# A change to a kernel

A Trainium2 kernel in raw Bass. Each change is traced through the code before it is run; then its result is given, and at the end why.

## The inputs

From the reference program:

~~~python
D_MODEL = 1024
BATCH = 1
SEQ = 512
DEPTH = 2
N_MIXERS = 2
N_A = (DEPTH + 1) // 2
N_B = DEPTH // 2
HG_EXPAND = 128
HG_HEADS = D_MODEL // 128
HG_FDIM = HG_HEADS * HG_EXPAND
HG_VDIM = D_MODEL // HG_HEADS
HG_CHUNK = 64
FOX_HEAD_DIM = 64
FOX_HEADS = D_MODEL // FOX_HEAD_DIM
FOX_BLOCK = 128
D_FF = 4 * D_MODEL
N_MOD = 6
EPS = 1e-6
kernel_name = "hybrid_hgrn2_fox_adaln_block"
_drawn_inputs = setup_inputs
def setup_inputs(seed: int = 0) -> dict:
    key = jax.random.key(seed)
    ks = jax.random.split(key, 20)
    D, F = D_MODEL, HG_FDIM
    nrm = jax.random.normal
    return {
        "x": nrm(ks[0], (BATCH, SEQ, D), jnp.float32),
        "c": nrm(ks[1], (BATCH, D), jnp.float32),
        "w_mod": nrm(ks[2], (DEPTH, D, N_MOD * D), jnp.float32) * (0.5 * D ** -0.5),
        "b_mod": nrm(ks[3], (DEPTH, N_MOD * D), jnp.float32) * 0.02,
        "norm1_w": 1.0 + 0.05 * nrm(ks[4], (DEPTH, D), jnp.float32),
        "norm2_w": 1.0 + 0.05 * nrm(ks[5], (DEPTH, D), jnp.float32),
        "hg_w_in": nrm(ks[6], (N_A, D, 2 * F + 2 * D), jnp.float32) * D ** -0.5,
        "hg_w_out": nrm(ks[7], (N_A, D, D), jnp.float32) * D ** -0.5,
        "hg_lb": 0.5 * nrm(ks[8], (DEPTH + 1, F), jnp.float32),
        "hg_gn_w": 1.0 + 0.05 * nrm(ks[9], (N_A, HG_VDIM), jnp.float32),
        "fox_w_in": nrm(ks[10], (N_B, D, 4 * D + FOX_HEADS), jnp.float32) * D ** -0.5,
        "fox_b_f": jax.random.uniform(ks[11], (N_B, FOX_HEADS), jnp.float32, 1.0, 4.0),
        "fox_qn_w": 1.0 + 0.05 * nrm(ks[12], (N_B, FOX_HEAD_DIM), jnp.float32),
        "fox_kn_w": 1.0 + 0.05 * nrm(ks[13], (N_B, FOX_HEAD_DIM), jnp.float32),
        "fox_w_out": nrm(ks[14], (N_B, D, D), jnp.float32) * D ** -0.5,
        "mlp_w1": nrm(ks[15], (DEPTH, D, D_FF), jnp.float32) * D ** -0.5,
        "mlp_w2": nrm(ks[16], (DEPTH, D_FF, D), jnp.float32) * D_FF ** -0.5,
        "final_w": 1.0 + 0.05 * nrm(ks[17], (D,), jnp.float32),
    }
def setup_inputs(seed=0):
    import zlib
    import numpy as np
    out = dict(_drawn_inputs(seed))
    spreads = {}
    factors = {'norm1_w': 3.949,
     'hg_lb': 8.0,
     'hg_gn_w': 4.854,
     'fox_qn_w': 21.494,
     'fox_kn_w': 8.0,
     'norm2_w': 4.5}
    for name, (base, spread) in spreads.items():
        noise = np.random.default_rng([zlib.crc32(name.encode()), seed]).standard_normal(out[name].shape)
        drawn = base * np.exp(spread * noise) if base else spread * noise
        out[name] = __import__('jax').numpy.asarray(drawn.astype(out[name].dtype))
    for name, factor in factors.items():
        out[name] = (out[name] * factor).astype(out[name].dtype)
    return out
~~~

## The kernel

This version passes the check below. Parts that the changes do not touch are left out, as marked.

~~~python
import numpy as np
import concourse.bass as bass
import concourse.mybir as mybir
from concourse.alu_op_type import AluOpType as ALU
from contextlib import ExitStack
F32 = mybir.dt.float32
F32R = mybir.dt.float32r
BF16 = mybir.dt.bfloat16
U8 = mybir.dt.uint8
ACT = mybir.ActivationFunctionType
AX = mybir.AxisListType
P = 128
T = 512
TT = T // P
D = 1024
KT = D // P
EPS = 1e-6
HEADS = 16
DH = 64
GROUPS = 4
GH = 2
FH = 4
GW = D // GROUPS
FF = 4 * D
HALF = FF // 2 // P
Q_IN, Q_OUT, Q_MLP = 0, 8, 10
LAYER_QUADS = 26
QUADS = 2 * LAYER_QUADS
C_N1, C_N2, C_FIN, C_LB, C_GN, C_QN, C_KN, C_BF, C_BMOD = 0, 16, 32, 40, 64, 65, 66, 67, 68
C_ALL = C_BMOD + 96
SH1, SC1, G1, SH2, SC2, G2 = (8 * i for i in range(6))
MASKED = 8
SPLITS = 10
def build(nc, x_t, c_row, stream, mod_rows, w_forget, params, out_t):
    keep = ExitStack()
    with keep:
        def sem(name):
            return keep.enter_context(nc.semaphore(name))
        def sb(name, shape, dt, ctx=keep):
            return ctx.enter_context(nc.sbuf_tensor(name, shape, dt))
# ... lines 41 to 44 left out
        par = sb("par", [P, C_ALL], F32)
        mod = sb("mod", [P, 96], F32)
        gain = sb("gain", [P, 4 * KT], F32)
        small = sb("small", [P, 64], F32)
        dots = sb("dots", [P, 4], F32)
        qkw = sb("qkw", [P, 1], F32)
        ident = sb("ident", [P, P], F32)
        identb = sb("identb", [P, P], BF16)
        causal = sb("causal", [P, P], BF16)
        mhalf = sb("mhalf", [P, 32], F32)
        ssq = sb("ssq", [P, 64], F32)
        rst = sb("rst", [P, 64], F32)
        den = sb("den", [P, 64], F32)
        meand = sb("meand", [P, 2], F32)
        scr = [sb(f"scr{i}", [P, T], F32) for i in range(2)]
        sqb = sb("sqb", [P, T], F32)
        acc = sb("acc", [P, T], F32)
        layer0 = ExitStack()
        mring = sb("mring", [P, 2, D], F32, layer0)
        cb = sb("cb", [P, D], F32, layer0)
        masks = sb("masks", [P, MASKED, P], U8, layer0)
        lbc = sb("lbc", [P, 6 * KT], F32, layer0)
        hg = ExitStack()
        h0 = [sb(n, [P, KT, T], F32R, hg) for n in ("h0hi", "h0lo")]
        head0 = ExitStack()
        modf = sb("modf", [P, 2 * KT, D], F32, head0)
        head0.close()
        hq, hk, hf = (sb(n, [P, 2 * GH, T], F32, hg) for n in ("hq", "hk", "hf"))
        hv = sb("hv", [P, TT, T], F32, hg)
        hgate = sb("hgate", [P, GH, T], F32, hg)
# ... lines 75 to 101 left out
        fscr = nc.dram_tensor("negf", [HEADS, T], F32).ap()
        ps = [keep.enter_context(nc.psum_tensor(f"bank{i}", [P, T], F32)) for i in range(8)]
        raw_in = [sem(f"raw_in{i}") for i in range(4)]
        w_hi, w_lo = sem("w_hi"), sem("w_lo")
        pe_blk = sem("pe_blk")
        x_in = [sem(f"x_in{i}") for i in range(2)]
        par_in, wf_in, c_in = (sem(n) for n in ("par_in", "wf_in", "c_in"))
        modf_in = [sem(f"modf_in{i}") for i in range(KT)]
        mod_in = [sem(f"mod_in{i}") for i in range(2)]
        mod_used = sem("mod_used")
        mod_set = sem("mod_set")
        consts = sem("consts")
        masked = sem("masked")
        cact = sem("cact")
        scale_mul, scale_sum = sem("scale_mul"), sem("scale_sum")
        dv = sem("dv")
        gp = sem("gp")
        ac = sem("ac")
        lb_mx, lb_ex = sem("lb_mx"), sem("lb_ex")
        x_sq, x_upd = sem("x_sq"), sem("x_upd")
        x_acc = sem("x_acc")
        pe_half = sem("pe_half")
        n_sum, n_var, n_rst, n_bc = (sem(n) for n in ("n_sum", "n_var", "n_rst", "n_bc"))
        h_t, h_hi, h_lo = (sem(n) for n in ("h_t", "h_hi", "h_lo"))
        ev_q, ev_f, ev_v, ev_g = (sem(n) for n in ("ev_q", "ev_f", "ev_v", "ev_g"))
        kf = sem("kf")
        lvl, sel, qup, kup, kread = (sem(n) for n in ("lvl", "sel", "qup", "kup", "kread"))
# ... lines 129 to 142 left out
        ot_tr = sem("ot_tr")
        fy_t, fy_hi, fy_lo = (sem(n) for n in ("fy_t", "fy_hi", "fy_lo"))
        out_t_ready, out_done = sem("out_t_ready"), sem("out_done")
        SHARED = 3
        TH = T // 2
        NORM0_BANKS = ps[2:4]
        OUT_UPD, MLP_UPD, LAST_UPD = 12, 8, 10
        UPD_AT = [0, 12, 20, 30, 42, 50]
        SQ_AT = {1: 8, 2: 20, 3: 30, 4: 42}
        ADD_AT = {1: 7, 2: 16, 3: 23, 4: 32}
        SUMS_BANK = {1: (0, 6), 2: (2, 3), 3: (0, 6), 4: (2, 3)}
        SPREAD_BANK = {1: (4, 5), 2: (2, 3), 3: (4, 5), 4: (2, 3)}
        def from_w_out(n):
            return n in (1, 3)
        def part(th):
            return slice(TH * th, TH * th + TH)
        def norm_at(n, th):
            return 2 * n + th
        def h_at(n, th, k):
            return KT + 2 * KT * (n - 1) + KT * th + k + 1
        def squares_at(n, th):
            return SQ_AT[n] + ((8, 12) if from_w_out(n) else (8, 10))[th]
        def adds_at(n, th):
            return ADD_AT[n] + ((6, 9) if from_w_out(n) else (6, 7))[th]
# ... lines 167 to 169 left out
        UNITS = FH * TT
        full = [[i] for i in range(10)] + [[10, 11], [12, 13], [14, 15]]
        HALVES = [full] * (GROUPS - 1) + [[[0], [1], [2], [3]] + [[]] * 9]
        ENDS = [[[i // 2 for i in slot if i % 2] for slot in step] for step in HALVES]
        FHALVES = [[[u] for u in range(UNITS)]] * (GROUPS - 1) + [[[0], [1], [2], [], [3]] + [[]] * (UNITS - 5)]
        FENDS = [[[i // 2 for i in slot if i % 2] for slot in step] for step in FHALVES]
        TURN_ORDER = [[(0, 0), (1, 0), (0, 1), (1, 1)]] + [[(0, 0), (0, 1), (1, 0), (1, 1)]] * (GROUPS - 1)
        TURN_AT = {2: (0, 1, 1), 10: (1, 0, 0), 12: (1, 0, 1), 14: (1, 1, 0)}
        def unit(u):
            return u // (2 * TT), u // 2 % TT, u % 2
        def turns_done(s, f, w):
            return 4 * s + TURN_ORDER[s].index((f, w)) + 1
# ... lines 182 to 194 left out
        EARLY = KT - KT // GROUPS
        HPIECES = [0, 0, 0, 0, 2, 2, 2, 2, 2, 2, 4, 4, 4]
        FPIECES = [0, 0, 0, 2, 0, 2, 1, 2, 1, 1, 1, 1, 1, 1, 1, 2]
        V, S, G, PE = nc.vector, nc.scalar, nc.gpsimd, nc.tensor
# ... lines 199 to 202 left out
        def cols(t, i):
            return t[:, P * i:P * (i + 1)]
# ... lines 205 to 209 left out
        block = keep.enter_context(nc.Block())
        @block.sync
        def _(sp):
            sp.dma_start(cb[:, :], c_row.partition_broadcast(P)).then_inc(c_in, 16)
            sp.dma_start(par[:, :], params).then_inc(par_in, 16)
            for i in range(2):
                sp.dma_start(x[:, 4 * i:4 * i + 4, :], x_t[:, 4 * i:4 * i + 4, :]).then_inc(x_in[i], 16)
            def first_rows(k):
                rows = mod_rows[0:2 * KT].rearrange("(h m) p k -> p h m k", h=2)
                sp.dma_start(modf[:, :, :].rearrange("p (h m) k -> p h m k", h=2)[:, :, k, :],
                             rows[:, :, k, :]).then_inc(modf_in[k], 16)
            def weight(quad, j):
                sp.dma_start(raw[:, j, :], stream[bass.ds(quad * 4 + j, 1)].rearrange("b p n -> (b p) n")
                             ).then_inc(raw_in[j], 16)
            def modulation(m, s):
                sp.wait_ge(mod_used, m - 1)
                sp.dma_start(mring[:, s, :], mod_rows[bass.ds(m + 16, 1)].rearrange("b p n -> (b p) n")
                             ).then_inc(mod_in[s], 16)
            first_rows(0)
            first_rows(1)
            for j in range(4):
                weight(0, j)
            for k in range(2, KT):
                first_rows(k)
            for j in range(4):
                sp.wait_ge(w_lo, j + 1)
                weight(1, j)
                if j < 2:
                    sp.dma_start(mring[:, j, :], mod_rows[16 + j]).then_inc(mod_in[j], 16)
                else:
                    modulation(j, j % 2)
# ... lines 241 to 262 left out
        def _(act):
# ... lines 264 to 272 left out
            def square(n, upd, i, add, t, cols_, dst):
                act.wait_ge(x_upd, upd)
                act.wait_ge(x_acc, add)
                S.activation(dst[:, cols_], x[:, t, cols_], ACT.Square).then_inc(x_sq, 1)
            def square_half(n, th, t):
                r, full_ = (0, 4) if from_w_out(n) else (2, 6)
                upd = UPD_AT[r + 3 * (n > 2)] + full_ + (KT - full_) * th + t - full_ + 1
                add = ADD_AT[n] + full_ - 1 + (KT - full_ - 1) * th + t - full_
                square(n, upd, 0, add, t, part(th), sqb)
            act.wait_ge(c_in, 16)
            S.activation(cb[:, :], cb[:, :], ACT.Silu).then_inc(cact, 1)
            act.wait_ge(lb_mx, 1)
            S.activation(lbc[:, 24:48], lbc[:, 0:24], ACT.Exp).then_inc(lb_ex, 1)
            for k in range(KT):
                if k % 4 == 0:
                    act.wait_ge(x_in[k // 4], 16)
                if k >= 2:
                    act.wait_ge(x_acc, k - 1)
                S.activation((sqb, scr[0])[k % 2][:, :], x[:, k, :], ACT.Square).then_inc(x_sq, 1)
            for j in range(4):
                act.wait_ge(raw_in[j], 16)
                S.activation(whi[:, j, :], raw[:, j, :], ACT.Copy).then_inc(w_hi, 1)
            for k in range(KT):
                act.wait_ge(h_t, k + 1)
                S.activation(h0[0][:, k, :], scr[k % 2][:, :], ACT.Identity,
                             bias=mod[:, SH1 + k:SH1 + k + 1]).then_inc(h_hi, 1)
                if SHARED <= k + 1 < KT:
                    m = KT + k + 1
                    act.wait_ge(scale_mul, k + 2 - SHARED)
                    S.activation(modf[:, m, :], modf[:, m, :], ACT.Copy,
                                 accum_out=mod[:, m:m + 1]).then_inc(scale_sum, 1)
            def hg_dense(s, b):
                n = 6 + 8 * s + b
                g, j = s + 1, b % 2
                at = 2 * (g % 2) + j
                act.wait_ge(pe_blk, n + 1)
                if s < 0 and b < 6:
                    hi_ahead(n // 4, n % 4)
                if b < 2:
                    S.activation(hgate[:, j, :], ps[6 + j][:, :], ACT.Silu).then_inc(ev_g, 1)
                elif b < 4:
                    if g >= 2:
                        act.wait_ge(y_t, 2 * (g - 2) + 2)
                    S.activation(hq[:, at, :], ps[4 + j][:, :], ACT.Silu).then_inc(ev_q, 1)
                elif b < 6:
                    S.activation(hf[:, at, :], ps[6 + j][:, :], ACT.Sigmoid)
                    S.activation(hk[:, at, :], ps[6 + j][:, :], ACT.Sigmoid, scale=-1.0).then_inc(ev_f, 1)
                elif b == 7:
                    for i in range(2):
                        S.activation(hv[:, 2 * i:2 * i + 2, GW * (g % 2):GW * (g % 2) + GW],
                                     ps[(4 if g else 2) + i][:, :].rearrange("p (t v) -> p t v", v=GW), ACT.Copy).then_inc(ev_v, 1)
                if s >= 0 or b >= 6:
                    hi_ahead(n // 4, n % 4)
# ... lines 326 to 412 left out
            L = LAYER_QUADS
# ... lines 414 to 493 left out
        def _(pool):
# ... lines 495 to 502 left out
            G.tensor_copy(identb[:, :], ident[:, :]).then_inc(gp, 1)
            G.memset(causal[:, :], 0.0).then_inc(gp, 1)
            pool.wait_ge(gp, 5)
            G.affine_select(out=causal[:, :], in_=causal[:, :], compare_op=ALU.is_ge, fill=-3e38,
                            base=0, pattern=[[-1, P]], channel_multiplier=1).then_inc(gp, 1)
            pool.wait_ge(gp, 6)
            G.memset(dots[:, 0:1], 0.0).then_inc(consts, 1)
            n = 6
            for lv in range(MASKED):
                pool.wait_ge(gp, n)
                if lv:
                    m = 1 << (lv - 1)
                    nb = P // (2 * m)
                    v = scr[1][:, 0:P].rearrange("p (b h m) -> p b h m", h=2, m=m)
                    G.memset(v[:, :, 0, :], 0.0)
                    G.memset(v[:, :, 1, :], 1.0).then_inc(gp, 1)
                    pool.wait_ge(gp, n + 1)
                    G.affine_select(out=v[:, :, 1, :], in_=v[:, :, 1, :], compare_op=ALU.is_ge, fill=0.0,
                                    base=0, pattern=[[-2 * m, nb], [0, m]], channel_multiplier=1).then_inc(gp, 1)
                    pool.wait_ge(gp, n + 2)
                    G.affine_select(out=v[:, :, 1, :], in_=v[:, :, 1, :], compare_op=ALU.is_gt, fill=0.0,
                                    base=m, pattern=[[2 * m, nb], [0, m]], channel_multiplier=-1).then_inc(gp, 1)
                    pool.wait_ge(gp, n + 3)
                    G.tensor_copy(masks[:, lv, :], scr[1][:, 0:P]).then_inc(gp, 1)
                    n += 4
            pool.wait_ge(gp, n)
            G.memset(scr[1][:, 0:1], 0.0).then_inc(masked, 1)
            def lo(quad_plus, j):
                pool.wait_ge(w_hi, quad_plus * 4 + j + 1)
                G.tensor_tensor(wlo[:, j, :], raw[:, j, :], whi[:, j, :].bitcast(F32), ALU.subtract).then_inc(w_lo, 1)
            def root(ready, ready_at, n, done, at=0):
                pool.wait_ge(ready, ready_at)
                G.tensor_tensor(rst[:, at:at + n], ssq[:, at:at + n], mhalf[:, 0:n], ALU.pow).then_inc(done, 1)
            root(n_var, 1, TT, n_rst)
            for j in range(4):
                lo(0, j)
            pool.wait_ge(cact, 1)
            for k in range(SHARED, KT):
                pool.wait_ge(modf_in[k], 16)
                G.tensor_tensor(modf[:, KT + k, :], modf[:, KT + k, :], cb[:, :], ALU.mult).then_inc(scale_mul, 1)
            for s in range(GROUPS):
                p0 = 2 * (s % 2)
# ... lines 545 to 574 left out
        def _(pe):
            def split(quad, j):
                pe.wait_ge(w_hi, quad * 4 + j + 1)
                pe.wait_ge(w_lo, quad * 4 + j + 1)
            def product(out, w, k, hh, first, last):
                wh, wl = whi[:, w, P * k:P * k + P], wlo[:, w, P * k:P * k + P]
                PE.matmul(out, wh, hh[0], start=first, stop=False)
                PE.matmul(out, wh, hh[1], start=False, stop=False)
                return PE.matmul(out, wl, hh[0], start=False, stop=last)
            def feature_block(quad, j, bank, h, k0=0, first=True, last=True):
                split(quad, j)
                for k in range(KT):
                    mm = product(ps[bank][:, :], j, k, [h[0][:, k0 + k, :], h[1][:, k0 + k, :]],
                                 first and k == 0, last and k == KT - 1)
                mm.then_inc(pe_blk, 1)
# ... lines 590 to 595 left out
                    if between is not None and k in between:
                        between[k]()
                return mm
            def norm_0():
                sums, spread = NORM0_BANKS
                pe.wait_ge(x_acc, KT - 1)
                for t in range(TT):
                    PE.matmul(sums[:, t:t + 1], cols(acc, t), meand[:, 0:1], start=t == 0, stop=False,
                              skip_group_check=True)
                pe.wait_ge(x_sq, KT)
                for t in range(TT):
                    mm = PE.matmul(sums[:, t:t + 1], cols(scr[0], t), meand[:, 0:1], start=False, stop=True,
                                   skip_group_check=True)
                mm.then_inc(n_sum, 1)
                pe.wait_ge(n_rst, 1)
                for t in range(TT):
                    mm = PE.matmul(cols(spread, t), rst[:, t:t + 1].broadcast_to([P, P]), ident[:, :],
                                   start=True, stop=True)
                mm.then_inc(n_bc, 1)
            def sums(n, th):
                bank = ps[SUMS_BANK[n][th]]
                pe.wait_ge(x_acc, adds_at(n, th))
                pe.wait_ge(x_sq, squares_at(n, th))
                for i in range(2):
                    PE.matmul(bank[:, i:i + 1], cols(acc, 2 * th + i), meand[:, 0:1], start=i == 0, stop=False,
                              skip_group_check=True)
                for i in range(2):
                    mm = PE.matmul(bank[:, i:i + 1], cols(sqb, 2 * th + i), meand[:, 0:1], start=False, stop=True,
                                   skip_group_check=True)
                mm.then_inc(n_sum, 1)
# ... lines 626 to 632 left out
                                   start=True, stop=True)
                mm.then_inc(n_bc, 1)
            pe.wait_ge(consts, 1)
            norm_0()
            def half_feature(n, half, bank, h, between=None):
                if half == 0:
                    split(n // 4, n % 4)
                for k in range(4 * half, 4 * half + 4):
                    mm = product(ps[bank][:, :], n % 4, k, [h[0][:, k, :], h[1][:, k, :]], k == 0, k == KT - 1)
                    if between is not None and k == 4 * half + 1:
                        between()
                if half:
                    mm.then_inc(pe_blk, 1)
# ... lines 646 to 674 left out
                    half_feature(n, half, (6, 4, 6)[b // 2] + j, h0)
                else:
                    quarter_token(n, i - 12, 4 if g else 2, h0)
            def together(jobs, h, ready):
                for k in range(KT):
                    pe.wait_ge(h_lo, ready + k + 1)
                    for quad, j, bank in jobs:
                        if k == 0:
                            split(quad, j)
                        mm = product(ps[bank][:, :], j, k, [h[0][:, k, :], h[1][:, k, :]], k == 0, k == KT - 1)
                        if k == KT - 1:
                            mm.then_inc(pe_blk, 1)
            together([(0, j, 4 + j) for j in range(4)], h0, 0)
            for i in range(12, 16):
                hg_half(-1, i)
            def hg_core(s, slot):
# ... lines 691 to 830 left out
            L = LAYER_QUADS
# ... lines 832 to 982 left out
        def _(dve):
            chain = [0]
            def link(ins):
                chain[0] += 1
                ins.then_inc(dv, 1)
                dve.wait_ge(dv, chain[0])
            def eps_var(bank_cols, n, at=0):
                return V.tensor_scalar(ssq[:, at:at + n], bank_cols, EPS, None, ALU.add)
            def t_of_0(k):
                if k >= 2:
                    dve.wait_ge(h_lo, k - 1)
                V.scalar_tensor_tensor(out=scr[k % 2][:, :], in0=x[:, k, :], scalar=gain[:, k:k + 1],
                                       in1=NORM0_BANKS[1][:, :], op0=ALU.mult, op1=ALU.mult).then_inc(h_t, 1)
            def lower_0(k):
                dve.wait_ge(h_hi, k + 1)
                V.scalar_tensor_tensor(out=h0[1][:, k, :], in0=scr[k % 2][:, :],
                                       scalar=mod[:, SH1 + k:SH1 + k + 1],
                                       in1=h0[0][:, k, :].bitcast(F32), op0=ALU.add,
                                       op1=ALU.subtract).then_inc(h_lo, 1)
            def variance(n, th):
                dve.wait_ge(n_sum, norm_at(n, th))
                eps_var(ps[SUMS_BANK[n][th]][:, 0:2], 2, 2 * th).then_inc(n_var, 1)
            def normed_tokens(n, th, first, end, h, shift):
                if first == 0:
# ... lines 1007 to 1029 left out
            def lower(quad, j):
                dve.wait_ge(w_hi, quad * 4 + j + 1)
                V.tensor_tensor(wlo[:, j, :], raw[:, j, :], whi[:, j, :].bitcast(F32), ALU.subtract).then_inc(w_lo, 1)
# ... lines 1033 to 1054 left out
            link(V.reciprocal(small[:, 16:24], small[:, 8:16]))
            V.tensor_tensor(lbc[:, 0:8], lbc[:, 24:32], small[:, 16:24], ALU.mult)
            link(V.tensor_tensor(lbc[:, 8:16], small[:, 0:8], small[:, 16:24], ALU.mult))
            def first_dots(k):
                dve.wait_ge(modf_in[k], 16)
                for m in (k, KT + k) if k < SHARED else (k,):
                    ins = V.tensor_tensor_reduce(out=modf[:, m, :], in0=modf[:, m, :], in1=cb[:, :], scale=1.0,
                                                 scalar=0.0, op0=ALU.mult, op1=ALU.add, accum_out=mod[:, m:m + 1])
                link(ins)
                if k >= SHARED:
                    dve.wait_ge(scale_sum, k + 1 - SHARED)
                for m in (k, KT + k):
                    ins = V.tensor_tensor(mod[:, m:m + 1], mod[:, m:m + 1], par[:, C_BMOD + m:C_BMOD + m + 1], ALU.add)
                link(ins)
                link(V.scalar_tensor_tensor(out=gain[:, k:k + 1], in0=mod[:, SC1 + k:SC1 + k + 1], scalar=1.0,
                                            in1=par[:, C_N1 + k:C_N1 + k + 1], op0=ALU.add, op1=ALU.mult))
            link(V.memset(acc[:, :], 0.0))
            for k in range(KT - 1):
                dve.wait_ge(x_sq, k + 1)
                if k:
                    dve.wait_ge(x_acc, k)
                V.tensor_tensor(acc[:, :], acc[:, :], (sqb, scr[0])[k % 2][:, :], ALU.add).then_inc(x_acc, 1)
            dve.wait_ge(cact, 1)
            first_dots(0)
            dve.wait_ge(n_sum, 1)
            eps_var(NORM0_BANKS[0][:, 0:TT], TT).then_inc(n_var, 1)
            first_dots(1)
            dve.wait_ge(n_bc, 1)
            dve.wait_ge(masked, 1)
            t_of_0(0)
            for k in range(KT):
                if k + 1 < KT:
                    if k:
                        first_dots(k + 1)
                    t_of_0(k + 1)
                lower_0(k)
            def hg_dense(s, b):
                n, g, j = 6 + 8 * s + b, s + 1, b % 2
                if b in (4, 5):
                    at = 2 * (g % 2) + j
                    dve.wait_ge(ev_f, 2 * g + j + 1)
                    c = 2 * g + j
                    V.tensor_scalar(hf[:, at, :], hf[:, at, :], lbc[:, 8 + c:9 + c], lbc[:, c:c + 1],
                                    ALU.mult, ALU.add)
                    V.tensor_scalar(hk[:, at, :], hk[:, at, :], lbc[:, 8 + c:9 + c], None, ALU.mult).then_inc(kf, 1)
                if s < 0:
                    lower_ahead(n)
                elif n > 6:
                    lower_ahead(n - 1)
                modulation(n // 4, n % 4)
                if n == 31:
                    lower_ahead(31)
# ... lines 1107 to 1264 left out
            L = LAYER_QUADS
            def sums(g, w):
                for i in range(2):
                    dve.wait_ge(fx_q, 4 * g + 2 * w + i + 1)
                    V.tensor_reduce(out=ssq[:, 16 * w + 8 * i:16 * w + 8 * i + 8],
                                    in_=(sqb, acc)[i][:, :].rearrange("p (a d) -> p a d", d=DH), axis=AX.X,
                                    op=ALU.add).then_inc(fss, 1)
                dve.wait_ge(fss, 4 * g + 2 * w + 2)
                V.tensor_scalar(ssq[:, 16 * w:16 * w + 16], ssq[:, 16 * w:16 * w + 16], 1.0 / DH, EPS,
                                ALU.mult, ALU.add).then_inc(f_var, 1)
# ... lines 1275 to 1383 left out
            dve.wait_ge(fy_lo, KT)
            turnover(3, LAYER_QUADS + Q_OUT, 48 + G1, 6, h3, 48 + SH2)
            mlp(1, a1, 48 + G2, 10, None, None)
_INS = ("x_t", "c_row", "stream", "mod_rows", "w_forget", "params")
def _laid_out(i):
    def feature_block(w, n):
        return w[:, P * n:P * n + P].reshape(KT, P, P).transpose(1, 0, 2).reshape(P, D)
    def token_blocks(w, c0):
# ... lines 1392 to 1416 left out
        for half in range(2):
# ... lines 1418 to 1421 left out
                    blocks.append(feature_block(w2[k0:k0 + D], n))
    stream = np.stack(blocks)
    mod_rows = np.ascontiguousarray(i["w_mod"].transpose(0, 2, 1)).reshape(2 * 48, P, D)
    gate = np.zeros((D, P), np.float32)
    gate[:, 0:HEADS] = fox_in[:, 4 * D:]
    def columns(v):
        return v.reshape(-1, P).T
    bias = np.zeros((P, 1), np.float32)
    bias[0:HEADS, 0] = i["fox_b_f"][0]
    twice = [np.concatenate([i[n][0], i[n][0]])[:, None] for n in ("fox_qn_w", "fox_kn_w")]
    params = np.concatenate(
        [columns(i["norm1_w"].reshape(-1)), columns(i["norm2_w"].reshape(-1)), columns(i["final_w"]),
         columns(i["hg_lb"].reshape(-1)), i["hg_gn_w"][0][:, None], *twice, bias,
         columns(i["b_mod"].reshape(-1))], axis=1)
    x_t = np.ascontiguousarray(i["x"][0].T).reshape(KT, P, T).transpose(1, 0, 2)
    return {"x_t": x_t, "c_row": i["c"], "stream": stream, "mod_rows": mod_rows,
            "w_forget": feature_block(gate, 0), "params": params}
def kernel(**inputs):
    import concourse.bacc as bacc
    from concourse.bass_utils import run_bass_kernel_spmd
    laid = _laid_out({n: np.asarray(a) for n, a in inputs.items()})
    nc = bacc.Bacc("TRN2", target_bir_lowering=False, num_devices=1)
    arrays, args = {}, []
    for name in _INS:
        arrays[name] = np.ascontiguousarray(laid[name])
        args.append(nc.dram_tensor(name, arrays[name].shape, F32, kind="ExternalInput").ap())
    args.append(nc.dram_tensor("out_t", (P, KT, T), F32, kind="ExternalOutput").ap())
    build(nc, *args)
    r = run_bass_kernel_spmd(nc, [arrays], core_ids=[0])
    got = np.asarray(r.results[0]["out_t"])
    return np.ascontiguousarray(got.transpose(2, 1, 0).reshape(1, T, D))
~~~

## The check

Each version is built for the chip and then run in the instruction-level simulator with its race detector on. The run must end, and the outputs must be finite and agree with the reference within bounds. A version can fail by a data race, a semaphore race, a deadlock, NaN or inf, wrong values, a read of memory that it has not written, or a refusal by the build. The simulator fills memory that was never written with NaN and refuses most reads of bytes that still belong to an earlier tile.

## Change 1, to the kernel above

~~~diff
--- before.py
+++ after.py
@@ -27,11 +27,13 @@
 LAYER_QUADS = 26
 QUADS = 2 * LAYER_QUADS
 C_N1, C_N2, C_FIN, C_LB, C_GN, C_QN, C_KN, C_BF, C_BMOD = 0, 16, 32, 40, 64, 65, 66, 67, 68
-C_ALL = C_BMOD + 96
+C_C = C_BMOD + 96
+C_ALL = C_C + 8
 SH1, SC1, G1, SH2, SC2, G2 = (8 * i for i in range(6))
 MASKED = 8
 SPLITS = 10
-def build(nc, x_t, c_row, stream, mod_rows, w_forget, params, out_t):
+SHIFTS, SCALES = 2, 4
+def build(nc, x_t, stream, mod_rows, w_forget, params, out_t):
     keep = ExitStack()
     with keep:
         def sem(name):
@@ -47,6 +49,8 @@
         gain = sb("gain", [P, 4 * KT], F32)
         small = sb("small", [P, 64], F32)
         dots = sb("dots", [P, 4], F32)
+        csil = sb("csil", [P, KT], F32)
+        part_dot = sb("part_dot", [P, KT], F32)
         qkw = sb("qkw", [P, 1], F32)
         ident = sb("ident", [P, P], F32)
         identb = sb("identb", [P, P], BF16)
@@ -64,10 +68,12 @@
         cb = sb("cb", [P, D], F32, layer0)
         masks = sb("masks", [P, MASKED, P], U8, layer0)
         lbc = sb("lbc", [P, 6 * KT], F32, layer0)
+        mtmp = sb("mtmp", [P, P], F32, layer0)
         hg = ExitStack()
         h0 = [sb(n, [P, KT, T], F32R, hg) for n in ("h0hi", "h0lo")]
         head0 = ExitStack()
         modf = sb("modf", [P, 2 * KT, D], F32, head0)
+        xn = sb("xn", [P, KT, T], F32, head0)
         head0.close()
         hq, hk, hf = (sb(n, [P, 2 * GH, T], F32, hg) for n in ("hq", "hk", "hf"))
         hv = sb("hv", [P, TT, T], F32, hg)
@@ -104,15 +110,17 @@
         raw_in = [sem(f"raw_in{i}") for i in range(4)]
         w_hi, w_lo = sem("w_hi"), sem("w_lo")
         pe_blk = sem("pe_blk")
-        x_in = [sem(f"x_in{i}") for i in range(2)]
-        par_in, wf_in, c_in = (sem(n) for n in ("par_in", "wf_in", "c_in"))
-        modf_in = [sem(f"modf_in{i}") for i in range(KT)]
+        x_in = [sem(f"x_in{i}") for i in range(4)]
+        par_in, wf_in = sem("par_in"), sem("wf_in")
+        modf_in = [sem(f"modf_in{i}") for i in range(2 * KT)]
         mod_in = [sem(f"mod_in{i}") for i in range(2)]
         mod_used = sem("mod_used")
         mod_set = sem("mod_set")
         consts = sem("consts")
         masked = sem("masked")
-        cact = sem("cact")
+        cact, c_bc, cb_in = sem("cact"), sem("c_bc"), sem("cb_in")
+        sq0, add0, sq0_used = sem("sq0"), sem("add0"), sem("sq0_used")
+        mv, mv_used = sem("mv"), sem("mv_used")
         scale_mul, scale_sum = sem("scale_mul"), sem("scale_sum")
         dv = sem("dv")
         gp = sem("gp")
@@ -122,6 +130,7 @@
         x_acc = sem("x_acc")
         pe_half = sem("pe_half")
         n_sum, n_var, n_rst, n_bc = (sem(n) for n in ("n_sum", "n_var", "n_rst", "n_bc"))
+        h_32 = sem("h_32")
         h_t, h_hi, h_lo = (sem(n) for n in ("h_t", "h_hi", "h_lo"))
         ev_q, ev_f, ev_v, ev_g = (sem(n) for n in ("ev_q", "ev_f", "ev_v", "ev_g"))
         kf = sem("kf")
@@ -143,13 +152,12 @@
         ot_tr = sem("ot_tr")
         fy_t, fy_hi, fy_lo = (sem(n) for n in ("fy_t", "fy_hi", "fy_lo"))
         out_t_ready, out_done = sem("out_t_ready"), sem("out_done")
-        SHARED = 3
         TH = T // 2
         NORM0_BANKS = ps[2:4]
         OUT_UPD, MLP_UPD, LAST_UPD = 12, 8, 10
         UPD_AT = [0, 12, 20, 30, 42, 50]
-        SQ_AT = {1: 8, 2: 20, 3: 30, 4: 42}
-        ADD_AT = {1: 7, 2: 16, 3: 23, 4: 32}
+        SQ_AT = {1: 0, 2: 12, 3: 22, 4: 34}
+        ADD_AT = {1: 0, 2: 9, 3: 16, 4: 25}
         SUMS_BANK = {1: (0, 6), 2: (2, 3), 3: (0, 6), 4: (2, 3)}
         SPREAD_BANK = {1: (4, 5), 2: (2, 3), 3: (4, 5), 4: (2, 3)}
         def from_w_out(n):
@@ -210,14 +218,11 @@
         block = keep.enter_context(nc.Block())
         @block.sync
         def _(sp):
-            sp.dma_start(cb[:, :], c_row.partition_broadcast(P)).then_inc(c_in, 16)
             sp.dma_start(par[:, :], params).then_inc(par_in, 16)
-            for i in range(2):
-                sp.dma_start(x[:, 4 * i:4 * i + 4, :], x_t[:, 4 * i:4 * i + 4, :]).then_inc(x_in[i], 16)
-            def first_rows(k):
-                rows = mod_rows[0:2 * KT].rearrange("(h m) p k -> p h m k", h=2)
-                sp.dma_start(modf[:, :, :].rearrange("p (h m) k -> p h m k", h=2)[:, :, k, :],
-                             rows[:, :, k, :]).then_inc(modf_in[k], 16)
+            for i in range(4):
+                sp.dma_start(x[:, 2 * i:2 * i + 2, :], x_t[:, 2 * i:2 * i + 2, :]).then_inc(x_in[i], 16)
+            def first_rows(m):
+                sp.dma_start(modf[:, m, :], mod_rows[m]).then_inc(modf_in[m], 16)
             def weight(quad, j):
                 sp.dma_start(raw[:, j, :], stream[bass.ds(quad * 4 + j, 1)].rearrange("b p n -> (b p) n")
                              ).then_inc(raw_in[j], 16)
@@ -225,12 +230,13 @@
                 sp.wait_ge(mod_used, m - 1)
                 sp.dma_start(mring[:, s, :], mod_rows[bass.ds(m + 16, 1)].rearrange("b p n -> (b p) n")
                              ).then_inc(mod_in[s], 16)
-            first_rows(0)
-            first_rows(1)
-            for j in range(4):
-                weight(0, j)
-            for k in range(2, KT):
+            for k in range(KT):
+                first_rows(KT + k)
+                if k < 2:
+                    weight(0, 2 * k)
                 first_rows(k)
+                if k < 2:
+                    weight(0, 2 * k + 1)
             for j in range(4):
                 sp.wait_ge(w_lo, j + 1)
                 weight(1, j)
@@ -279,28 +285,43 @@
                 upd = UPD_AT[r + 3 * (n > 2)] + full_ + (KT - full_) * th + t - full_ + 1
                 add = ADD_AT[n] + full_ - 1 + (KT - full_ - 1) * th + t - full_
                 square(n, upd, 0, add, t, part(th), sqb)
-            act.wait_ge(c_in, 16)
-            S.activation(cb[:, :], cb[:, :], ACT.Silu).then_inc(cact, 1)
+            act.wait_ge(par_in, 16)
+            S.activation(csil[:, :], par[:, C_C:C_C + KT], ACT.Silu).then_inc(cact, 1)
             act.wait_ge(lb_mx, 1)
             S.activation(lbc[:, 24:48], lbc[:, 0:24], ACT.Exp).then_inc(lb_ex, 1)
-            for k in range(KT):
-                if k % 4 == 0:
-                    act.wait_ge(x_in[k // 4], 16)
-                if k >= 2:
-                    act.wait_ge(x_acc, k - 1)
-                S.activation((sqb, scr[0])[k % 2][:, :], x[:, k, :], ACT.Square).then_inc(x_sq, 1)
-            for j in range(4):
+            for i in range(4):
+                act.wait_ge(x_in[i], 16)
+                if i >= 2:
+                    act.wait_ge(add0, i - 1)
+                S.activation(scr[i % 2][:, :], x[:, 2 * i, :], ACT.Square).then_inc(sq0, 1)
+            act.wait_ge(c_bc, 1)
+            for i in range(2):
+                S.activation(cb[:, T * i:T * i + T], ps[i][:, :], ACT.Copy).then_inc(cb_in, 1)
+            def first_hi(j):
                 act.wait_ge(raw_in[j], 16)
                 S.activation(whi[:, j, :], raw[:, j, :], ACT.Copy).then_inc(w_hi, 1)
-            for k in range(KT):
+            def upper_0(k):
                 act.wait_ge(h_t, k + 1)
-                S.activation(h0[0][:, k, :], scr[k % 2][:, :], ACT.Identity,
-                             bias=mod[:, SH1 + k:SH1 + k + 1]).then_inc(h_hi, 1)
-                if SHARED <= k + 1 < KT:
-                    m = KT + k + 1
-                    act.wait_ge(scale_mul, k + 2 - SHARED)
+                if k >= 2:
+                    act.wait_ge(h_lo, k - 1)
+                else:
+                    act.wait_ge(n_sum, 1)
+                S.activation(scr[k % 2][:, :], xn[:, k, :], ACT.Identity, scale=gain[:, k:k + 1],
+                             bias=mod[:, SH1 + k:SH1 + k + 1]).then_inc(h_32, 1)
+                act.wait_ge(h_32, k + 1)
+                S.activation(h0[0][:, k, :], scr[k % 2][:, :], ACT.Copy).then_inc(h_hi, 1)
+            first_hi(0)
+            first_hi(1)
+            upper_0(0)
+            first_hi(2)
+            first_hi(3)
+            for k in range(1, KT):
+                if k >= SCALES:
+                    m = KT + k
+                    act.wait_ge(scale_mul, k - SCALES + 1)
                     S.activation(modf[:, m, :], modf[:, m, :], ACT.Copy,
                                  accum_out=mod[:, m:m + 1]).then_inc(scale_sum, 1)
+                upper_0(k)
             def hg_dense(s, b):
                 n = 6 + 8 * s + b
                 g, j = s + 1, b % 2
@@ -507,26 +528,26 @@
                             base=0, pattern=[[-1, P]], channel_multiplier=1).then_inc(gp, 1)
             pool.wait_ge(gp, 6)
             G.memset(dots[:, 0:1], 0.0).then_inc(consts, 1)
-            n = 6
-            for lv in range(MASKED):
+            at_gp = [6]
+            def mask(lv):
+                n = at_gp[0]
+                m = 1 << (lv - 1)
+                nb = P // (2 * m)
+                v = mtmp[:, :].rearrange("p (b h m) -> p b h m", h=2, m=m)
                 pool.wait_ge(gp, n)
-                if lv:
-                    m = 1 << (lv - 1)
-                    nb = P // (2 * m)
-                    v = scr[1][:, 0:P].rearrange("p (b h m) -> p b h m", h=2, m=m)
-                    G.memset(v[:, :, 0, :], 0.0)
-                    G.memset(v[:, :, 1, :], 1.0).then_inc(gp, 1)
-                    pool.wait_ge(gp, n + 1)
-                    G.affine_select(out=v[:, :, 1, :], in_=v[:, :, 1, :], compare_op=ALU.is_ge, fill=0.0,
-                                    base=0, pattern=[[-2 * m, nb], [0, m]], channel_multiplier=1).then_inc(gp, 1)
-                    pool.wait_ge(gp, n + 2)
-                    G.affine_select(out=v[:, :, 1, :], in_=v[:, :, 1, :], compare_op=ALU.is_gt, fill=0.0,
-                                    base=m, pattern=[[2 * m, nb], [0, m]], channel_multiplier=-1).then_inc(gp, 1)
-                    pool.wait_ge(gp, n + 3)
-                    G.tensor_copy(masks[:, lv, :], scr[1][:, 0:P]).then_inc(gp, 1)
-                    n += 4
-            pool.wait_ge(gp, n)
-            G.memset(scr[1][:, 0:1], 0.0).then_inc(masked, 1)
+                G.memset(v[:, :, 0, :], 0.0)
+                G.memset(v[:, :, 1, :], 1.0).then_inc(gp, 1)
+                pool.wait_ge(gp, n + 1)
+                G.affine_select(out=v[:, :, 1, :], in_=v[:, :, 1, :], compare_op=ALU.is_ge, fill=0.0,
+                                base=0, pattern=[[-2 * m, nb], [0, m]], channel_multiplier=1).then_inc(gp, 1)
+                pool.wait_ge(gp, n + 2)
+                G.affine_select(out=v[:, :, 1, :], in_=v[:, :, 1, :], compare_op=ALU.is_gt, fill=0.0,
+                                base=m, pattern=[[2 * m, nb], [0, m]], channel_multiplier=-1).then_inc(gp, 1)
+                pool.wait_ge(gp, n + 3)
+                G.tensor_copy(masks[:, lv, :], mtmp[:, :]).then_inc(gp, 1)
+                at_gp[0] += 4
+            for lv in (1, 2, 3):
+                mask(lv)
             def lo(quad_plus, j):
                 pool.wait_ge(w_hi, quad_plus * 4 + j + 1)
                 G.tensor_tensor(wlo[:, j, :], raw[:, j, :], whi[:, j, :].bitcast(F32), ALU.subtract).then_inc(w_lo, 1)
@@ -534,11 +555,15 @@
                 pool.wait_ge(ready, ready_at)
                 G.tensor_tensor(rst[:, at:at + n], ssq[:, at:at + n], mhalf[:, 0:n], ALU.pow).then_inc(done, 1)
             root(n_var, 1, TT, n_rst)
-            for j in range(4):
+            for j in range(1, 4):
                 lo(0, j)
-            pool.wait_ge(cact, 1)
-            for k in range(SHARED, KT):
-                pool.wait_ge(modf_in[k], 16)
+            for lv in range(4, MASKED):
+                mask(lv)
+            pool.wait_ge(gp, at_gp[0])
+            G.memset(mtmp[:, 0:1], 0.0).then_inc(masked, 1)
+            pool.wait_ge(cb_in, 2)
+            for k in range(SCALES, KT):
+                pool.wait_ge(modf_in[KT + k], 16)
                 G.tensor_tensor(modf[:, KT + k, :], modf[:, KT + k, :], cb[:, :], ALU.mult).then_inc(scale_mul, 1)
             for s in range(GROUPS):
                 p0 = 2 * (s % 2)
@@ -596,22 +621,38 @@
                     if between is not None and k in between:
                         between[k]()
                 return mm
+            def spread_c():
+                pe.wait_ge(cact, 1)
+                for k in range(KT):
+                    mm = PE.matmul(cols(ps[k // 4], k % 4), csil[:, k:k + 1].broadcast_to([P, P]), ident[:, :],
+                                   start=True, stop=True)
+                mm.then_inc(c_bc, 1)
             def norm_0():
-                sums, spread = NORM0_BANKS
-                pe.wait_ge(x_acc, KT - 1)
-                for t in range(TT):
-                    PE.matmul(sums[:, t:t + 1], cols(acc, t), meand[:, 0:1], start=t == 0, stop=False,
-                              skip_group_check=True)
-                pe.wait_ge(x_sq, KT)
-                for t in range(TT):
-                    mm = PE.matmul(sums[:, t:t + 1], cols(scr[0], t), meand[:, 0:1], start=False, stop=True,
-                                   skip_group_check=True)
-                mm.then_inc(n_sum, 1)
+                sums = NORM0_BANKS[0]
+                for i in range(4):
+                    pe.wait_ge(add0, i + 1)
+                    if i == 3:
+                        pe.wait_ge(sq0, 4)
+                    for a in ((sqb, acc)[i % 2], scr[1])[:2 if i == 3 else 1]:
+                        for t in range(TT):
+                            mm = PE.matmul(sums[:, t:t + 1], cols(a, t), meand[:, 0:1], start=i == 0 and t == 0,
+                                           stop=i == 3, skip_group_check=True)
+                    mm.then_inc(sq0_used if i < 3 else n_sum, 1)
+            def spread_0():
                 pe.wait_ge(n_rst, 1)
                 for t in range(TT):
-                    mm = PE.matmul(cols(spread, t), rst[:, t:t + 1].broadcast_to([P, P]), ident[:, :],
+                    mm = PE.matmul(cols(NORM0_BANKS[1], t), rst[:, t:t + 1].broadcast_to([P, P]), ident[:, :],
                                    start=True, stop=True)
                 mm.then_inc(n_bc, 1)
+            def row_dot(n, m):
+                pe.wait_ge(modf_in[m], 16)
+                pe.wait_ge(n_var, 1)
+                if n:
+                    pe.wait_ge((h_t, mv_used)[n % 2] if n < 5 else mv_used, (n + 1) // 2)
+                for k in range(KT):
+                    mm = PE.matmul(NORM0_BANKS[0][:, 16 + m:17 + m], cols(modf[:, m, :], k), csil[:, k:k + 1],
+                                   start=k == 0, stop=k == KT - 1, skip_group_check=True)
+                mm.then_inc(mv, 1)
             def sums(n, th):
                 bank = ps[SUMS_BANK[n][th]]
                 pe.wait_ge(x_acc, adds_at(n, th))
@@ -633,7 +674,12 @@
                                    start=True, stop=True)
                 mm.then_inc(n_bc, 1)
             pe.wait_ge(consts, 1)
+            spread_c()
             norm_0()
+            row_dot(0, SC1)
+            spread_0()
+            row_dot(1, SH1)
+            row_dot(2, SC1 + 1)
             def half_feature(n, half, bank, h, between=None):
                 if half == 0:
                     split(n // 4, n % 4)
@@ -675,16 +721,17 @@
                     half_feature(n, half, (6, 4, 6)[b // 2] + j, h0)
                 else:
                     quarter_token(n, i - 12, 4 if g else 2, h0)
-            def together(jobs, h, ready):
-                for k in range(KT):
-                    pe.wait_ge(h_lo, ready + k + 1)
-                    for quad, j, bank in jobs:
-                        if k == 0:
-                            split(quad, j)
-                        mm = product(ps[bank][:, :], j, k, [h[0][:, k, :], h[1][:, k, :]], k == 0, k == KT - 1)
-                        if k == KT - 1:
-                            mm.then_inc(pe_blk, 1)
-            together([(0, j, 4 + j) for j in range(4)], h0, 0)
+            later_dots = {(0, 1): (3, SH1 + 1), (0, 2): (4, SC1 + 2), (1, 1): (5, SC1 + 3)}
+            for k in range(KT):
+                pe.wait_ge(h_lo, k + 1)
+                for j in range(4):
+                    if k == 0:
+                        split(0, j)
+                    mm = product(ps[4 + j][:, :], j, k, [h0[0][:, k, :], h0[1][:, k, :]], k == 0, k == KT - 1)
+                    if k == KT - 1:
+                        mm.then_inc(pe_blk, 1)
+                    if (k, j) in later_dots:
+                        row_dot(*later_dots[k, j])
             for i in range(12, 16):
                 hg_half(-1, i)
             def hg_core(s, slot):
@@ -988,17 +1035,12 @@
                 dve.wait_ge(dv, chain[0])
             def eps_var(bank_cols, n, at=0):
                 return V.tensor_scalar(ssq[:, at:at + n], bank_cols, EPS, None, ALU.add)
-            def t_of_0(k):
-                if k >= 2:
-                    dve.wait_ge(h_lo, k - 1)
-                V.scalar_tensor_tensor(out=scr[k % 2][:, :], in0=x[:, k, :], scalar=gain[:, k:k + 1],
-                                       in1=NORM0_BANKS[1][:, :], op0=ALU.mult, op1=ALU.mult).then_inc(h_t, 1)
+            def normed_0(k):
+                V.tensor_tensor(xn[:, k, :], x[:, k, :], NORM0_BANKS[1][:, :], ALU.mult)
             def lower_0(k):
                 dve.wait_ge(h_hi, k + 1)
-                V.scalar_tensor_tensor(out=h0[1][:, k, :], in0=scr[k % 2][:, :],
-                                       scalar=mod[:, SH1 + k:SH1 + k + 1],
-                                       in1=h0[0][:, k, :].bitcast(F32), op0=ALU.add,
-                                       op1=ALU.subtract).then_inc(h_lo, 1)
+                V.tensor_tensor(h0[1][:, k, :], scr[k % 2][:, :], h0[0][:, k, :].bitcast(F32),
+                                ALU.subtract).then_inc(h_lo, 1)
             def variance(n, th):
                 dve.wait_ge(n_sum, norm_at(n, th))
                 eps_var(ps[SUMS_BANK[n][th]][:, 0:2], 2, 2 * th).then_inc(n_var, 1)
@@ -1055,39 +1097,70 @@
             link(V.reciprocal(small[:, 16:24], small[:, 8:16]))
             V.tensor_tensor(lbc[:, 0:8], lbc[:, 24:32], small[:, 16:24], ALU.mult)
             link(V.tensor_tensor(lbc[:, 8:16], small[:, 0:8], small[:, 16:24], ALU.mult))
-            def first_dots(k):
-                dve.wait_ge(modf_in[k], 16)
-                for m in (k, KT + k) if k < SHARED else (k,):
-                    ins = V.tensor_tensor_reduce(out=modf[:, m, :], in0=modf[:, m, :], in1=cb[:, :], scale=1.0,
-                                                 scalar=0.0, op0=ALU.mult, op1=ALU.add, accum_out=mod[:, m:m + 1])
-                link(ins)
-                if k >= SHARED:
-                    dve.wait_ge(scale_sum, k + 1 - SHARED)
-                for m in (k, KT + k):
-                    ins = V.tensor_tensor(mod[:, m:m + 1], mod[:, m:m + 1], par[:, C_BMOD + m:C_BMOD + m + 1], ALU.add)
-                link(ins)
-                link(V.scalar_tensor_tensor(out=gain[:, k:k + 1], in0=mod[:, SC1 + k:SC1 + k + 1], scalar=1.0,
-                                            in1=par[:, C_N1 + k:C_N1 + k + 1], op0=ALU.add, op1=ALU.mult))
-            link(V.memset(acc[:, :], 0.0))
-            for k in range(KT - 1):
-                dve.wait_ge(x_sq, k + 1)
-                if k:
-                    dve.wait_ge(x_acc, k)
-                V.tensor_tensor(acc[:, :], acc[:, :], (sqb, scr[0])[k % 2][:, :], ALU.add).then_inc(x_acc, 1)
-            dve.wait_ge(cact, 1)
-            first_dots(0)
+            V.tensor_scalar(small[:, 24:32], par[:, C_BMOD + SC1:C_BMOD + SC1 + KT], 1.0, None, ALU.add)
+            for i in range(4):
+                dve.wait_ge(x_in[i], 16)
+                if i >= 2:
+                    dve.wait_ge(sq0_used, i - 1)
+                b = (sqb, acc)[i % 2][:, :]
+                ins = V.tensor_tensor(b, x[:, 2 * i + 1, :], x[:, 2 * i + 1, :], ALU.mult)
+                if i < 3:
+                    link(ins)
+                    dve.wait_ge(sq0, i + 1)
+                    ins = V.tensor_tensor(b, b, scr[i % 2][:, :], ALU.add)
+                ins.then_inc(add0, 1)
+            def first_gain(k, total):
+                return V.tensor_scalar(gain[:, k:k + 1], total, small[:, 24 + k:25 + k], par[:, C_N1 + k:C_N1 + k + 1],
+                                       ALU.add, ALU.mult)
+            def gain_of_row(n, k):
+                dve.wait_ge(mv, n + 1)
+                return first_gain(k, NORM0_BANKS[0][:, 16 + SC1 + k:17 + SC1 + k]).then_inc(mv_used, 1)
+            def shift_of_row(n, k):
+                dve.wait_ge(mv, n + 1)
+                at = C_BMOD + SH1 + k
+                V.tensor_scalar(mod[:, SH1 + k:SH1 + k + 1], NORM0_BANKS[0][:, 16 + SH1 + k:17 + SH1 + k],
+                                par[:, at:at + 1], None, ALU.add).then_inc(h_t, 1)
+            def shift_dot(k):
+                dve.wait_ge(modf_in[SH1 + k], 16)
+                to = (part_dot[:, k:k + 1], mod[:, SH1 + k:SH1 + k + 1])
+                at = C_BMOD + SH1 + k
+                for i in range(2):
+                    half = modf[:, SH1 + k, T * i:T * i + T]
+                    ins = V.tensor_tensor_reduce(out=half, in0=half, in1=ps[i][:, :], scale=1.0,
+                                                 scalar=(par[:, at:at + 1], to[0])[i], op0=ALU.mult, op1=ALU.add,
+                                                 accum_out=to[i])
+                    if i == 0:
+                        link(ins)
+                return ins
             dve.wait_ge(n_sum, 1)
             eps_var(NORM0_BANKS[0][:, 0:TT], TT).then_inc(n_var, 1)
-            first_dots(1)
+            lower(0, 0)
+            gain_of_row(0, 0)
             dve.wait_ge(n_bc, 1)
+            normed_0(0)
+            shift_of_row(1, 0)
+            normed_0(1)
+            lower_0(0)
+            gain_of_row(2, 1)
+            shift_of_row(3, 1)
+            normed_0(2)
+            lower_0(1)
+            gain_of_row(4, 2)
+            dve.wait_ge(c_bc, 1)
+            shift_dot(2).then_inc(h_t, 1)
+            normed_0(3)
+            gain_of_row(5, 3)
+            shift_dot(3).then_inc(h_t, 1)
+            lower_0(2)
+            for k in range(4, KT):
+                normed_0(k)
+                shift_dot(k)
+                lower_0(k - 1)
+                dve.wait_ge(scale_sum, k - SCALES + 1)
+                first_gain(k, mod[:, SC1 + k:SC1 + k + 1]).then_inc(h_t, 1)
+            lower_0(KT - 1)
             dve.wait_ge(masked, 1)
-            t_of_0(0)
-            for k in range(KT):
-                if k + 1 < KT:
-                    if k:
-                        first_dots(k + 1)
-                    t_of_0(k + 1)
-                lower_0(k)
+            dve.wait_ge(cb_in, 2)
             def hg_dense(s, b):
                 n, g, j = 6 + 8 * s + b, s + 1, b % 2
                 if b in (4, 5):
@@ -1384,7 +1457,7 @@
             dve.wait_ge(fy_lo, KT)
             turnover(3, LAYER_QUADS + Q_OUT, 48 + G1, 6, h3, 48 + SH2)
             mlp(1, a1, 48 + G2, 10, None, None)
-_INS = ("x_t", "c_row", "stream", "mod_rows", "w_forget", "params")
+_INS = ("x_t", "stream", "mod_rows", "w_forget", "params")
 def _laid_out(i):
     def feature_block(w, n):
         return w[:, P * n:P * n + P].reshape(KT, P, P).transpose(1, 0, 2).reshape(P, D)
@@ -1422,6 +1495,8 @@
                     blocks.append(feature_block(w2[k0:k0 + D], n))
     stream = np.stack(blocks)
     mod_rows = np.ascontiguousarray(i["w_mod"].transpose(0, 2, 1)).reshape(2 * 48, P, D)
+    for m in list(range(SHIFTS)) + [KT + k for k in range(SCALES)]:
+        mod_rows[m] = feature_block(i["w_mod"][0], m)
     gate = np.zeros((D, P), np.float32)
     gate[:, 0:HEADS] = fox_in[:, 4 * D:]
     def columns(v):
@@ -1432,9 +1507,9 @@
     params = np.concatenate(
         [columns(i["norm1_w"].reshape(-1)), columns(i["norm2_w"].reshape(-1)), columns(i["final_w"]),
          columns(i["hg_lb"].reshape(-1)), i["hg_gn_w"][0][:, None], *twice, bias,
-         columns(i["b_mod"].reshape(-1))], axis=1)
+         columns(i["b_mod"].reshape(-1)), columns(i["c"].reshape(-1))], axis=1)
     x_t = np.ascontiguousarray(i["x"][0].T).reshape(KT, P, T).transpose(1, 0, 2)
-    return {"x_t": x_t, "c_row": i["c"], "stream": stream, "mod_rows": mod_rows,
+    return {"x_t": x_t, "stream": stream, "mod_rows": mod_rows,
             "w_forget": feature_block(gate, 0), "params": params}
 def kernel(**inputs):
     import concourse.bacc as bacc
~~~

### Trace

1. The diff, in order.
 - Constants: `C_C`=164, `C_ALL`=172, `SHIFTS, SCALES = 2, 4`; the `c_row` argument goes.
 - New SBUF: `csil`, `part_dot` [P,8], `mtmp` [P,128] in layer0, `xn` [P,8,512] in head0 after `modf`.
 - Semaphores: `x_in` and `modf_in` widened; new `c_bc, cb_in, sq0, add0, sq0_used, mv, mv_used, h_32`; `c_in` gone. `SQ_AT` drops by 8, `ADD_AT` by 7.
 - SP: x in four pieces, rows one at a time.
 - ACT: Silu of c columns, four squares, `cb` copied from banks 0 and 1, `upper_0`.
 - Pool: masks through `mtmp`; `lo(0,0)` goes to DVE.
 - PE: `spread_c`, new `norm_0`, `row_dot`, `spread_0`, interleaved dots.
 - DVE: new head. Host: some `mod_rows` transposed into feature blocks, c columns appended.

2. Counts. Old `x_sq` had 8 increments in the head and `x_acc` 7; both are now zero there. `SQ_AT` 8,20,30,42 becomes 0,12,22,34 and `ADD_AT` 7,16,23,32 becomes 0,9,16,25: uniform shifts. `square_half` and `adds_at` use these constants. `h_t`, `h_hi`, `h_lo` keep 8: `h_t` gets shift_of_row twice, shift_dot(2), shift_dot(3), then four `first_gain`, total 8. `h_at` starts at KT, consistent. `n_sum`, `n_var`, `n_rst`, `n_bc` one each. `w_hi` and `w_lo` four each. `pe_blk` four. Consistent.

3. `w_lo` order. Is the increment by two engines a race? DVE `lower(0,0)` makes the first; Pool `lo(0,1..3)` the others, with SP waiting `w_lo >= j+1` before reloading `raw[j]` and PE `split(0,j)` waiting `w_lo >= j+1`. DVE's `lower(0,0)` comes after `eps_var(...).then_inc(n_var,1)`. Pool's `root(n_var,1,...)` waits n_var and then does `lo(0,1)`, which waits only `w_hi >= 2`. Nothing makes Pool wait for DVE's lower(0,0). So `w_lo >= 1` may be met by Pool's lo(0,1) while DVE is still in lower(0,0). Does another edge close it? DVE lower(0,0) waits `w_hi >= 1`; Pool waits `w_hi >= 2`, after pow on 4 columns. No link between w_lo increments. SP's `sp.wait_ge(w_lo, 1)` then `weight(1,0)` overwrites `raw[:,0]`, read by DVE.

4. Is there an indirect order? Pool's root produces `n_rst`, a signal out of Pool. Pool between root and lo(0,1) waits only `w_hi`. `w_hi` 2 comes from ACT `first_hi(1)`, which follows `first_hi(0)` with no DVE wait; `upper_0(0)` sits after it and waits `h_t >= 1`. For `lo(0,2)`, the wait is `w_hi >= 3`, from `first_hi(2)`, issued after `upper_0(0)`, which waits `h_t >= 1`. `h_t` 1 comes from DVE `shift_of_row(1,0)`, after lower(0,0) in DVE program order. So lo(0,2) and lo(0,3) follow lower(0,0), but lo(0,1) is concurrent. First two increments of `w_lo` come from DVE and Pool in either order.

5. Who waits on `w_lo >= 1`? SP's reload of raw[0], and PE's split(0,0). PE's waits come after `h_lo >= 1`, from DVE's lower_0(0), later in DVE order, so that one is ordered. SP's loop is preceded only by DMA issues. So SP's `w_lo >= 1` can be met by Pool's increment with DVE's read of `raw[:,0]` not done: `weight(1,0)` writes raw[0] unordered with that read. `w_lo >= 2` needs both, so j=1 is sound. The question is whether the detector calls it a semaphore race or a data race. The wait for 1 can be met by either of two unordered increments; that is the semaphore-race description itself. The same pair leaves the DMA write of raw[0] unordered with the DVE read.

6. Did other code already mix engines on `w_lo`? Later, DVE's `lower_ahead` continues; those are ordered through PE or otherwise. For the head the old code had all four on Pool. The new split is thus the first unordered pair printed.

7. Banks. `spread_c` fills banks 0 and 1; ACT reads them after `c_bc`, DVE's `shift_dot` reads the same banks after `c_bc`. ACT's copies precede its `first_hi(0)`, hence `upper_0(0)`; DVE's shift_dot(2) follows lower_0(1), which waits `h_hi >= 2`, after the copies in ACT's queue. No collision there. `NORM0_BANKS[0]` is bank 2: row_dot(0) waits n_var; row_dot(1) waits `mv_used >= 1`, row_dot(2) `h_t >= 1`, row_dot(3) `mv_used >= 2`, row_dot(4) `h_t >= 2`, row_dot(5) `mv_used >= 3`. Each DVE read of bank 2 precedes the next matmul. Bank 3 holds the spread and is read by normed_0; PE does not rewrite it before lower_0(7).

8. SBUF hazards in the head. `normed_0(0)` has no increment, yet `upper_0` waits `h_t`, raised by a later DVE instruction; the Trainium skill says ScalarE, VectorE and GpSimdE queues are strict FIFO, so it is taken as complete. `scr[1]` at k=1: `upper_0(0)` waited `n_sum`, covering PE's reads; k=1 follows. `gain` for k=2 comes from gain_of_row(4,2), before shift_dot(2). shift_dot's second part uses `part_dot` after `link`. For k≥4, `mod[:,SC1+k]` awaits `scale_sum`.

9. Deadlock by hand. DVE's gain_of_row(0,0) needs mv 1, from PE after n_var. n_bc needs n_rst from Pool, after only three masks. row_dot(3) follows PE's `h_lo >= 1` at k=0, DVE's shift_of_row(3,1) follows lower_0(0): met. row_dot(5) at k=1 needs h_lo 2 from lower_0(1), before gain_of_row(5,3): met. SP's weights are issued before the w_lo waits. Closed. `xn` and `modf` take 16 + 64 KiB, mostly inside the address range hg later reuses; the total cannot be formed from the printed lines.

10. Weighing: numbers, banks and waits in the head balance, and the operand forms are ordinary. The one open place is `w_lo`: DVE's `lower(0,0)` and Pool's `lo(0,1)` increment it in no fixed order while SP waits for 1. This holds on any schedule as a missing order, whatever the timing. The forecast is a semaphore race, with the data race on `raw[:,0]` as its consequence.

Verdict before the run: it fails with a semaphore race (chance of passing: 9 in 100).

### Result

The version failed with a semaphore race.

~~~text
SemaphoreRace: SP (I-78) waits for semaphore $105 w_lo >= 1, which can be met by DVE (I-9409) (incremented it to 1) and also by Pool (I-2026) (incremented it to 2): on hardware the wait may pass after either.
~~~

## Trying a fix

Steps 3 and 5 found this fault: SP's `w_lo >= 1` can be met by DVE's `lower(0, 0)` or Pool's `lo(0, 1)`. Pool must wait for DVE's increment before making its own; waiting after `root` leaves `n_rst` undelayed and the split of work intact.

~~~diff
--- before.py
+++ after.py
@@ -556,4 +556,5 @@
                 G.tensor_tensor(rst[:, at:at + n], ssq[:, at:at + n], mhalf[:, 0:n], ALU.pow).then_inc(done, 1)
             root(n_var, 1, TT, n_rst)
+            pool.wait_ge(w_lo, 1)
             for j in range(1, 4):
                 lo(0, j)
~~~

With the wait, only DVE can make the first increment, and Pool's three follow it, so `raw[:, 0]` is reloaded only after `lower(0, 0)`. The counts stay unchanged. No cycle appears: that subtraction needs `n_sum` and `w_hi >= 1`, neither of which needs anything Pool does after `root`. The remaining risk is a second fault, hidden so far, in the shared memory of `xn` and `modf` or in left-out users of the shifted counts; the printed orders mostly hold. Chance of passing: 77 in 100.

The patched version passed the check.

The run confirms that the added wait clears the report and that no second fault shows in this check; the patched version was not run on a chip. The patch cures the fault, since Pool's first `w_lo` increment now follows DVE's. It gives up the overlap of `lo(0, 1)` with `lower(0, 0)`. Issuing `lower(0, 0)` before the `eps_var` that raises `n_var` would order them too, with `n_var` behind the subtract.

## Why change 1 failed

A wait for at least a count is safe from an increment that it did not count when that increment is ordered after the wait, or after the increments that the wait counted. The message names a pair ordered in neither way: SP's `w_lo >= 1` can be met by DVE's increment or by Pool's. Before the change, Pool's one queue put all four head increments in a fixed order.

A run on a chip could go wrong. The Trainium skill's page "Trainium Architecture — The Big Picture" says that engines run in parallel and synchronise only through semaphores, so `weight(1, 0)` could overwrite `raw[:, 0, :]` before DVE has read it.

The trace in hindsight. Steps 3 to 5 decided it, and they hold. Recounted: `h_t` gets 2+1+1+4 = 8, the `row_dot` waits are `mv_used` 1, `h_t` 1, `mv_used` 2, `h_t` 2, `mv_used` 3, and `xn` with `modf` is 16 + 64 KiB; all agree. Step 6's "ordered through PE or otherwise" rests on left-out lines, namely `lower_ahead` and `hi_ahead`. The doubt of step 5, which kind of report comes, is settled by the message. The patched version shows that the rest of the head clears this check.

To carry over. When one increment of a counting semaphore moves to a second engine, check every wait that leaves some of the increments uncounted: each uncounted increment that could meet the wait in place of a counted one must be ordered after the wait or after the increments that the wait counts, or the wait can pass after the wrong one.
